# A change to a kernel

A Trainium2 kernel in raw Bass. Each change is traced through the code before it is run; then its result is given, and at the end why.

## The inputs

From the reference program:

~~~python
D_MODEL = 1024
BATCH = 1
SEQ = 256
DEPTH = 1
HEAD_DIM = 64
N_BRANCH = 4
BRANCH_WIDTH = D_MODEL // 2
SWA_HEADS = BRANCH_WIDTH // HEAD_DIM
SWA_KV_HEADS = SWA_HEADS // 4
SWA_WINDOW = 128
SWA_BLOCK = 128
CONV_CH = BRANCH_WIDTH
CONV_WIDTH = 31
FOX_HEADS = BRANCH_WIDTH // HEAD_DIM
FOX_QBLOCK = 128
FOX_FGATE_BIAS = 3.0
MOBA_HEADS = BRANCH_WIDTH // HEAD_DIM
MOBA_BLOCK = 256
MOBA_TOPK = 3
MOBA_QCHUNK = 128
D_FF = 2816
FFN_CONV_WIDTH = 3
REL_BUCKETS = 32
REL_MAX_DIST = 128
N_BIAS_HEADS = SWA_HEADS + MOBA_HEADS
EPS = 1e-6
NEG = -1e30
IN_SIZES = (
    SWA_HEADS * HEAD_DIM, SWA_KV_HEADS * HEAD_DIM, SWA_KV_HEADS * HEAD_DIM,
    2 * CONV_CH,
    FOX_HEADS * HEAD_DIM, FOX_HEADS * HEAD_DIM, FOX_HEADS * HEAD_DIM, FOX_HEADS,
    MOBA_HEADS * HEAD_DIM, MOBA_HEADS * HEAD_DIM, MOBA_HEADS * HEAD_DIM,
    N_BRANCH * D_MODEL,
)
D_IN = sum(IN_SIZES)
IN_SPLITS = tuple(int(s) for s in np.cumsum(IN_SIZES)[:-1])
CHUNK = 64
Q_BLOCK = 128
X_HEADS = 4
def setup_inputs(seed=0):
    out = dict(first_inputs(seed))
    for name, value in second_inputs(seed + 1).items():
        if name != "x":
            out[name + "_2"] = value
    return out
def setup_inputs(seed=0):
    import zlib
    import numpy as np
    out = dict(_drawn_inputs(seed))
    spreads = {}
    factors = {'sinks': 3.907,
     'lambda_k2_2': 3.256,
     'xattn_norm_g_2': 5.12,
     'mem_norm_g_2': 5.295,
     'b_gu_2': 47.185,
     'b_down_2': 54.216,
     'final_norm_g_2': 7.928,
     'ffn_norm_g_2': 6.332,
     'b_router_2': 8.0}
    for name, (base, spread) in spreads.items():
        noise = np.random.default_rng([zlib.crc32(name.encode()), seed]).standard_normal(out[name].shape)
        drawn = base * np.exp(spread * noise) if base else spread * noise
        out[name] = __import__('jax').numpy.asarray(drawn.astype(out[name].dtype))
    for name, factor in factors.items():
        out[name] = (out[name] * factor).astype(out[name].dtype)
    return out
~~~

## The kernel

This version passes the check below. Parts that the changes do not touch are left out, as marked.

~~~python
import math
from contextlib import ExitStack
import concourse.bass as bass
import numpy as np
from concourse import mybir
F32 = mybir.dt.float32
F32R = mybir.dt.float32r
I32 = mybir.dt.int32
ALU = mybir.AluOpType
ACT = mybir.ActivationFunctionType
AX = mybir.AxisListType
P = 128
S = 256
TT = S // P
D = 1024
KT = D // P
BR = D // 2
BT = BR // P
# ... lines 19 to 27 left out
EPS1, EPS2 = 1e-6, 1e-5
NEG = -1e30
DIFF_H, DIFF_V = 4, 128
# ... lines 31 to 95 left out
    where, at = {}, 0
# ... lines 97 to 112 left out
class Done:
    def __init__(self, handle, by=1):
        self.handle, self.by, self.count, self.at = handle, by, 0, {}
    def step(self, *name):
        self.count += self.by
        if name:
            self.at[name] = self.count
        return self.handle, self.by
    def mark(self, *name):
        self.at[name] = self.count
    def last(self):
        return self, self.count
# ... lines 125 to 127 left out
    def __init__(self, engine, passed=None):
        self.engine, self.passed = engine, dict(passed or {})
    def wait_ge(self, done, value):
        if self.passed.get(done, 0) < value:
            self.passed[done] = value
            self.engine.wait_ge(done.handle, value)
class Banks:
# ... lines 135 to 139 left out
    def take(self, q, name, place=0):
        b = self.idle.pop(place)
        for done, step in self.until[b]:
            q.wait_ge(*done[step])
        self.of[name] = b
    def give(self, name, *until):
        b = self.of[name]
        self.until[b] = until
        self.idle.append(b)
class Split:
    def __init__(self, hi, lo):
        self.hi, self.lo = hi, lo
    def __getitem__(self, where):
        return Split(self.hi[where], self.lo[where])
def tiles(ap, n):
    return ap.rearrange("p (n s) -> p n s", n=n)
def hybrid_moe_program(nc, a, out, const_cols):
    ctx = ExitStack()
    with ctx:
# ... lines 159 to 172 left out
        def at(name, col, n, parts=P, dt=F32):
            return nc.alloc_sbuf_tensor_at(name, [parts, n], dt, offset=BASE + 4 * col)[:, :]
# ... lines 175 to 177 left out
        CONST, COLS = 0, -(-n_const // 8) * 8
        X = COLS + 4 * P
        H = X + KT * S
        HH = H + KT * S
        RSTD = HH + KT * S
# ... lines 183 to 189 left out
        cols_sb = at("cols_sb", COLS, 4 * P)
# ... lines 191 to 193 left out
        hs = Split(tiles(rounded("h_hi", HH, KT * S), KT), tiles(rounded("h_lo", H, KT * S), KT))
        rstd, mean_sb = at("rstd", RSTD, S), at("mean", RSTD + S, S)
# ... lines 196 to 198 left out
        banks = Banks()
        def bank(name):
            return bank_t[banks.of.get(name, 0)]
        sm_at = [SML]
        def small(name, n, parts=P, dt=F32):
            col = sm_at[0]
            sm_at[0] += -(-n // 8) * 8
            assert sm_at[0] <= POSI
            return at(name, col, n, parts, dt)
# ... lines 208 to 210 left out
        ident, ones = C("ident"), C("ones")
# ... lines 212 to 222 left out
        col_at, n_rows = {}, []
# ... lines 224 to 230 left out
        def col(name, i=0):
            return cols_sb[:, col_at[name] + i:col_at[name] + i + 1]
        relb = small("relb", BIAS_H, BUCKETS + 1)
        bfg = small("bfg", 1, FOX_H)
        sinks, neg_sinks = small("sinks", SWA_H), small("neg_sinks", SWA_H)
        wfc = small("wfc", KT * FOX_H).rearrange("p (k n) -> p k n", k=KT)
        wfc_s = Split(small("wfc_hi", KT * FOX_H, dt=F32R).rearrange("p (k n) -> p k n", k=KT),
                      small("wfc_lo", KT * FOX_H, dt=F32R).rearrange("p (k n) -> p k n", k=KT))
        lams = small("lams", 4 * HD)
# ... lines 240 to 246 stand in the diff
        stats = [small(f"stat{i}", 6) for i in range(8)]
        lamv, lprod = small("lamv", 4), small("lprod", HD)
        xin = at("xin", AR, 2 * D).rearrange("p (t d) -> p t d", t=TT)
        rows_sb = at("rows_sb", AR + 2048, 4 * P)
        YT = AR + 2560
        yt = tiles(at("yt", YT, 16 * S), 16)
        GATE = YT + 16 * S
        gate = tiles(at("gate", GATE, 32 * S), 32)
# ... lines 255 to 309 left out
        ffs = Split(tiles(rounded("ff_hi", free[0], FT * S), FT), tiles(rounded("ff_lo", GATE, FT * S), FT))
        assert free[0] + FT * S <= MEM
        free[0] = GATE
        up, uq, uk = (tiles(area(n, BT * S), BT) for n in ("up", "uq", "uk"))
        uv = area("uv", TT * BR).rearrange("p (t n) -> p t n", t=TT)
        MIX = free[0]
        mix = tiles(area("mix", KT * S), KT)
        mix_s = Split(tiles(rounded("mix_hi", HH, KT * S), KT), tiles(rounded("mix_lo", MIX, KT * S), KT))
# ... lines 318 to 323 stand in the diff
        cq, co = memt, mix
        es = [at(f"es{i}", GATE + i * 512, 512) for i in range(2)]
# ... lines 326 to 328 left out
        x_tok = area("x_tok", TT * D).rearrange("p (t d) -> p t d", t=TT)
        HTOK = free[0]
        ht_hi, ht_lo = (tiles(rounded(n, HTOK + i * TT * D, TT * D), TT) for i, n in enumerate(("h_tok_hi", "h_tok_lo")))
# ... lines 332 to 392 left out
        def memory_unit(i):
            columns(("ckv", i), w_ckv, i * 256)
# ... lines 395 to 451 left out
        def after_all(q, point):
            for d in ENDS:
                q.wait_ge(*d[point])
# ... lines 455 to 460 left out
        NORM_BANK = "norm sums"
        PROD = {}
        for n in MIX_ORDER[1:]:
            for half in range(2):
# ... lines 465 to 470 stand in the diff
        T_PLACES = tbl[:, 800:800 + 4 * OVER].rearrange("p (t n) -> p t n", n=OVER)
        T_OWNERS = tbl[:, 864:864 + OVER]
        def stat_of(kind, n):
            return stats[2 * KINDS.index(kind) + n % 2]
        def dmap(head, m):
            return dscore[head] if m == 0 else dscore[DIFF_H + head % 2]
# ... lines 477 to 483 stand in the diff
                return e.matmul(o, lhs, rhs, start=start, stop=stop, skip_group_check=True)
            def thrice(o, lhs, rhs, start, stop):
# ... lines 486 to 488 left out
            def turn(name, src, ready, by):
                for i in range(4):
                    banks.take(q, (name, i))
                    b = bank((name, i))
                    q.wait_ge(*ready(i))
                    for j in range(2):
                        for t in range(TT):
                            last = e.transpose(b[:, j * S + t * P:j * S + (t + 1) * P],
                                               src[:, t, (2 * i + j) * P:(2 * i + j + 1) * P], ident)
                    last.then_inc(*pe.step(name, i))
                    banks.give((name, i), (by(i), (name, i)))
            def sums(norm, dst, i, last=False):
                if i == 0:
# ... lines 502 to 507 stand in the diff
                    m.then_inc(*pe.step("sums", norm))
                    banks.give((norm, "sums"), (act, ("root", norm)))
            def half_unit(name, src, ready, half):
                b = bank(name)
                w = Split(*(tiles(t, KT) for t in (parts_of(name).hi, parts_of(name).lo)))
# ... lines 513 to 519 left out
            def project(name, src, ready, until, between=None):
                banks.take(q, name)
                half_unit(name, src, ready, 0)
                if between is not None:
                    between()
                half_unit(name, src, ready, 1).then_inc(*pe.step(*name))
                banks.give(name, until)
# ... lines 527 to 541 left out
            def memory_unit(i, between=None):
                if i < 4:
                    project(("ckv", i), ms, lambda k: pool["mem split", k], (act, ("ckv", i)), between=between)
                else:
                    project_tokens(("ckv", i), ms, lambda k: pool["mem split", k], (act, ("ckv", i)), between=between)
# ... lines 547 to 654 left out
            def conv_norm(s):
                if s in (16, 17):
# ... lines 657 to 659 left out
                    q.wait_ge(*(dve["conv taps"], act["conv squares"])[s - 16])
# ... lines 661 to 664 left out
            for n in range(8):
# ... lines 666 to 674 left out
                last = n == 7
# ... lines 676 to 688 left out
            for n in MIX_ORDER:
                for half in range(2):
                    name = ("br", n, half)
                    w = Split(*(tiles(t, BT) for t in (parts_of(name).hi, parts_of(name).lo)))
                    for jj in range(2):
                        mixed = ("mix", n, half, jj)
                        banks.take(q, mixed)
                        for j in range(2):
                            for k in range(BT):
                                q.wait_ge(*pool["branch split", n, k // 2])
                                q.wait_ge(*dve["lo", name, 2 * k // BT])
# ... lines 700 to 702 left out
                        banks.give(mixed, (dve, mixed))
# ... lines 704 to 706 left out
                    step += 1
            pe.mark("branches end")
            memory_unit(0)
# ... lines 710 to 717 stand in the diff
            pe.mark("ff start")
            memory_unit(1)
            for i in range(FT):
                project(("up", i), hs, h_of("ln2_g"), (dve, ("ff conv", i)))
            for j in range(4):
                banks.take(q, ("acc", j))
            for i in range(FT // 2):
                w = Split(*(tiles(t, 2) for t in (parts_of(("down", i)).hi, parts_of(("down", i)).lo)))
                for kk in range(2):
                    f = 2 * i + kk
                    q.wait_ge(*dve["lo", ("down", i), kk])
                    q.wait_ge(*pool["ff split", f])
                    for d in range(KT):
                        m = thrice(bank(("acc", d // 2))[:, d % 2 * S:(d % 2 + 1) * S], w[:, kk, d * P:(d + 1) * P], ffs[:, f, :],
                                   f == 0 and d % 2 == 0, f == FT - 1)
# ... lines 733 to 743 stand in the diff
            def rotate(n, t, i, ready):
                name = ("rot", n, i)
                banks.take(q, name)
                q.wait_ge(*ready)
                matmul(bank(name)[:, 0:S], C("rot"), t[:, i, :], True, True).then_inc(*pe.step(*name))
                banks.give(name, (dve, name))
            for i in range(2):
# ... lines 751 to 756 stand in the diff
                    rotate("uk", uk, j, dve["uk", i])
            for i in range(2):
                project(("upool", i), hs, h_of("attn_g"), (act, ("upool", i)))
            for head in range(DIFF_H):
                for m in range(2):
                    name, r = ("dscores", head, m), slice(m * HD, (m + 1) * HD)
                    banks.take(q, name)
                    q.wait_ge(*dve["rotated", "uq", head])
                    q.wait_ge(*dve["rotated", "uk", head])
                    for c, qs, ks, cs in ((PARTS[0], slice(128, 256), slice(0, 256), slice(0, 256)),
                                          (PARTS[1], slice(0, 128), slice(0, 128), slice(128, 256))):
                        matmul(bank(name)[:, c], uq[r, head, qs], uk[r, head, ks], True, False)
                        last = matmul(bank(name)[:, c], ident, C("chunk1")[:, cs], False, True)
                    last.then_inc(*pe.step(*name))
# ... lines 771 to 792 left out
            def head_sums():
                for head in range(DIFF_H):
# ... lines 795 to 797 left out
                    matmul(bank(name)[:, 0:S], ones, rot_tmp[head], True, True).then_inc(*pe.step(*name))
                    banks.give(name, (act, ("droot", head)))
            memory_unit(5, between=head_sums)
            pe.mark("xattn start")
            def mix_ready(k):
                return dve["mix split", k]
            for i in (0, 1):
                banks.take(q, ("out2", i))
                half_unit(("out2", i), mix_s, mix_ready, 0)
# ... lines 807 to 817 stand in the diff
            for i in range(4):
                project(("cq", i), hs, h_of("xattn_g"), (act, ("cq", i)))
            def cross_scores(head):
                name = ("cscores", head)
                banks.take(q, name)
# ... lines 823 to 871 left out
            for k in range(KT):
                q.wait_ge(*dve["h", "ffn_g", k])
# ... lines 874 to 949 left out
            def down(q, n, u):
# ... lines 951 to 1123 left out
        def gpsimd_program(e):
            q = Waits(e)
            q.wait_ge(*dve["relb ones"])
# ... lines 1127 to 1152 left out
            def split_branch(n):
                for half in range(2):
                    cs = slice(BT * n + 2 * half, BT * n + 2 * half + 2)
# ... lines 1156 to 1161 stand in the diff
            step = 0
            for i, n in enumerate(MIX_ORDER):
                if i < 3:
                    split_branch(MIX_ORDER[i + 1])
                for half in range(2):
                    for jj in range(2):
                        d0 = half * 4 + 2 * jj
                        if 0 < i < 3:
# ... lines 1170 to 1172 left out
                            e.tensor_tensor(merged[:, d0:d0 + 2, :], merged[:, d0:d0 + 2, :], tiles(prod[PROD[n, half, jj]], 2),
# ... lines 1174 to 1176 left out
                            q.wait_ge(*act["mem hi", k])
                            e.tensor_tensor(ms.lo[:, k, :], memn[:, k, :], ms.hi[:, k, :], ALU.subtract).then_inc(
                                *pool.step("mem split", k))
# ... lines 1180 to 1185 stand in the diff
                e.tensor_copy(ffs.hi[:, i, :], ff[:, i, :]).then_inc(*pool.step("ff hi", i))
                q.wait_ge(*pool["ff hi", i])
                e.tensor_tensor(ffs.lo[:, i, :], ff[:, i, :], ffs.hi[:, i, :], ALU.subtract).then_inc(*pool.step("ff split", i))
# ... lines 1189 to 1197 stand in the diff
                q.wait_ge(*act["upool", g // 2])
                q.wait_ge(*pool.last())
                e.tensor_copy(two[0][:, 16:16 + S], u).then_inc(*pool.step())
                cur = 0
                for i in range(g + 1):
                    s, d = two[cur], two[1 - cur]
                    q.wait_ge(*pool.last())
# ... lines 1205 to 1207 left out
                q.wait_ge(*pool.last())
                e.tensor_scalar(o, s[:, 16:16 + S], 1.0 / win, None, ALU.mult).then_inc(*pool.step())
                q.wait_ge(*pool.last())
                e.tensor_tensor(o[:, 0:16], s[:, 16:32], C("invc")[:, g * 16:(g + 1) * 16], ALU.mult).then_inc(*pool.step())
# ... lines 1212 to 1217 stand in the diff
                for c in range(2):
                    for part in range(2):
                        r0 = (2 * c + part) * NE
# ... lines 1221 to 1226 stand in the diff
                    cs = slice(i * 512, (i + 1) * 512)
                    q.wait_ge(*act["bias hi", i])
                    if c:
# ... lines 1230 to 1232 left out
            after_all(q, "moe")
            e.dma_start(bdn, a["b_down_2"][0]).then_inc(*bdn_in.step("bdn"))
            q.wait_ge(*pool["bias lo", 1])
            for n in range(NE):
# ... lines 1237 to 1240 left out
                if n == NE // 2:
                    e.dma_start(fg_row, a["final_norm_g_2"].rearrange("(o n) -> o n", o=1).broadcast_to([P, D])).then_inc(
                        *fg_in.step("fg"))
        def scalar_program(e):
            q = Waits(e)
            split_done = [0]
            def af(o, i, f, **k):
                return e.activation(o, i, f, **k)
# ... lines 1249 to 1258 left out
            def sqrt_table():
                af(spare[0:1, 0:1], ones[0:1, 0:1], ACT.Sqrt).then_inc(*act.step())
            def evac(name, dst, src, step, scale=None):
                q.wait_ge(*pe[step])
                if scale is None:
                    af(dst, src, ACT.Copy).then_inc(*act.step(*name))
                else:
                    af(dst, src, ACT.Copy, scale=scale).then_inc(*act.step(*name))
            def two_of(name):
                return tiles(bank(name)[:, :], 2)
            def squares(norm, dst, src, i, ready):
                q.wait_ge(*ready)
                af(dst[:, 2 * i:2 * i + 2, :], src[:, 2 * i:2 * i + 2, :], ACT.Square, scale=D ** -0.5).then_inc(
                    *act.step("square", norm, i))
            def root(norm, eps, over):
                q.wait_ge(*pe["sums", norm])
                q.wait_ge(*dve["eps"])
                if over:
                    q.wait_ge(*dve["h", over, 7])
                af(rstd, bank((norm, "sums"))[:, 0:S], ACT.Sqrt, bias=eps_col[eps]).then_inc(*act.step("root", norm))
            def round_h(norm, dst=None):
                for k in range(KT):
                    q.wait_ge(*dve["h", norm, k])
                    af(hs.hi[:, k, :], h[:, k, :], ACT.Copy).then_inc(*act.step("h hi", norm, k))
            def memory_unit(i):
                name = ("ckv", i)
                ahead(name)
                if i < 4:
                    evac(name, ck[:, 2 * i:2 * i + 2, :], two_of(name), name)
                else:
                    evac(name, cv[:, :, (i - 4) * 256:(i - 3) * 256], two_of(name), name)
# ... lines 1290 to 1297 left out
            sqrt_table()
            for i in (1, 3):
                evac(("x", i), x[:, 2 * i:2 * i + 2, :], two_of(("x", i)), ("x", i))
            for i in (1, 3):
                squares("ln1_g", h, x, i, act["x", i])
# ... lines 1303 to 1308 stand in the diff
                q.wait_ge(*pe[name])
                if c >= 2:
                    q.wait_ge(*dve["glu", c - 2])
                af(th_conv[c % 2], two_of(name)[:, 1, :], ACT.Tanh, scale=0.5).then_inc(*act.step("conv tanh", c))
# ... lines 1313 to 1318 left out
            af(ez, ez, ACT.Exp, scale=-1.0).then_inc(*act.step())
            q.wait_ge(*act.last())
# ... lines 1321 to 1342 left out
            def gates(i):
# ... lines 1344 to 1347 left out
                for j in range(2):
                    af(gate[:, 2 * i + j, :], two_of(name)[:, j, :], ACT.Tanh, bias=half_b[:, 2 * i + j:2 * i + j + 1],
                       scale=0.5).then_inc(*act.step("gz", i))
            def conv_norm(s):
                if s == 16:
                    sqrt_table()
                    q.wait_ge(*dve["conv centred"])
                    af(conv_sq, conv, ACT.Square, scale=BR ** -0.5).then_inc(*act.step("conv squares"))
                elif s == 18:
                    q.wait_ge(*pe["conv variance"])
                    af(mean_sb, bank("conv variance")[:, 0:S], ACT.Sqrt, bias=eps_col[EPS1]).then_inc(*act.step("conv root"))
                elif 19 <= s < 23:
                    q.wait_ge(*dve["conv scaled", s - 19])
                    af(conv_sq[:, s - 19, :], conv[:, s - 19, :], ACT.Tanh, scale=0.5).then_inc(*act.step("conv silu", s - 19))
# ... lines 1362 to 1436 left out
            def ff_tanh(i):
# ... lines 1438 to 1440 left out
                af(th_ff[i % 2], uf[i % 3][:, 0, :], ACT.Tanh, scale=0.5).then_inc(*act.step("ff tanh", i))
            for i in range(FT):
# ... lines 1443 to 1448 left out
                for j in range(2):
                    f = j * FT + i
                    af(uf[i % 3][:, j, :], two_of(name)[:, j, :], ACT.Identity, bias=col("ffn_b", f), scale=col("tap2", f)).then_inc(
# ... lines 1452 to 1455 left out
            for i in range(FT // 2):
                ahead(("down", i))
                if i == 3:
                    q.wait_ge(*dve["lambda sums"])
                    af(lamv[:, 0:2], lamv[:, 0:2], ACT.Exp).then_inc(*act.step("lambda exp"))
# ... lines 1461 to 1487 stand in the diff
            for head in range(DIFF_H):
                for m in range(2):
# ... lines 1490 to 1503 left out
            for head in range(DIFF_H):
                q.wait_ge(*dve["dheads", head])
                af(rot_tmp[head], mix[:, BT + head, :], ACT.Square, scale=DIFF_V ** -0.5).then_inc(*act.step("dsquares", head))
            for g in range(BT):
# ... lines 1508 to 1510 left out
                af(mix_s.hi[:, g, :], mix[:, g, :], ACT.Copy).then_inc(*act.step("mix hi", g))
            for head in range(DIFF_H):
                q.wait_ge(*pe["dsquares", head])
                af(rot_tmp[head], bank(("dsquares", head))[:, 0:S], ACT.Sqrt, bias=eps_col[EPS2]).then_inc(*act.step("droot", head))
            evac(("ckv", 5), cv[:, :, 256:512], two_of(("ckv", 5)), ("ckv", 5))
            for head in range(DIFF_H):
                q.wait_ge(*dve["dheads normed", head])
                af(mix_s.hi[:, BT + head, :], mix[:, BT + head, :], ACT.Copy).then_inc(*act.step("mix hi", BT + head))
# ... lines 1519 to 1540 left out
            def round_co(head):
                q.wait_ge(*dve["cheads", head])
                af(mix_s.hi[:, 2 * head:2 * head + 2, :], co[:, 2 * head:2 * head + 2, :], ACT.Copy).then_inc(*act.step("co hi", head))
# ... lines 1544 to 1582 left out
            def weighted(q, n):
# ... lines 1584 to 1586 left out
                af(y_hi, b_down[:, :], ACT.Copy, scale=gate_s[:, n % 4:n % 4 + 1]).then_inc(*mine.step("y hi", n))
# ... lines 1588 to 1600 left out
            with e.If(e.value_load(flag_sb[0:1, 0:1], min_val=0, max_val=S) > 0):
                o = Waits(e, q.passed)
                for n in range(NE, NE + OVER):
                    o.wait_ge(*over_pe["pick", n])
                    af(xg[0][:, :, 0:CAP], tiles(b_pick[:, :], KT), ACT.Copy).then_inc(*over_act.step("xg", n))
# ... lines 1606 to 1610 left out
            for t in range(TT):
                q.wait_ge(*dve["sum", t])
                af(y_sb[:, t, :], x_tok[:, t, :], ACT.Square, accum_out=scal[:, 8 + t:9 + t], scale=D ** -0.5).then_inc(
                    *act.step("out squares", t))
            for t in range(TT):
                q.wait_ge(*act["out squares", t])
                af(scal[:, 8 + t:9 + t], scal[:, 8 + t:9 + t], ACT.Sqrt, bias=eps_col[EPS2]).then_inc(*act.step("out root", t))
        def vector_program(e):
            q = Waits(e)
            split_done = [0]
            def tt(o, i, j, op):
                return e.tensor_tensor(o, i, j, op)
            def ts(o, i, s1, op1, s2=None, op2=None):
                if op2 is None:
                    return e.tensor_scalar(o, i, s1, None, op1)
                return e.tensor_scalar(o, i, s1, s2, op1, op2)
            def stt(o, i, s, j, op1, op2):
                return e.scalar_tensor_tensor(out=o, in0=i, scalar=s, in1=j, op0=op1, op1=op2)
            def own():
                q.wait_ge(*dve.last())
            def ahead(name, more=2):
                for u in split_order[split_done[0]:split_at[name] + more + 1]:
                    split_done[0] += 1
                    hi, full, lo = high_r[split_at[u] % HIGHS], full_of(u), parts_of(u).lo
                    for half in range(2):
                        cs = slice(half * 1024, (half + 1) * 1024)
                        q.wait_ge(*act["hi", u, half])
                        tt(lo[:, cs], full[:, cs], hi[:, cs], ALU.subtract).then_inc(*dve.step("lo", u, half))
            def two_of(name):
                return tiles(bank(name)[:, :], 2)
            def evac(name, dst, src, step):
                q.wait_ge(*pe[step])
                e.tensor_copy(dst, src).then_inc(*dve.step(*name))
            def squares(norm, dst, src, i, ready):
# ... lines 1645 to 1658 stand in the diff
                            *dve.step("h split", norm, k - 2))
            def memory_unit(i):
                ahead(("ckv", i))
# ... lines 1662 to 1668 stand in the diff
            ahead(("ub", 0), 0)
            q.wait_ge(*pe["cols"])
            for t, r in enumerate(n_rows):
                e.tensor_copy(cols_sb[:, t * P:t * P + r], bank("cols")[:, t * P:t * P + r]).then_inc(*dve.step("cols"))
            own()
            ts(col("subln"), col("subln"), 1.0 - LAM_INIT, ALU.mult).then_inc(*dve.step())
# ... lines 1675 to 1680 stand in the diff
            q.wait_ge(*sinks_in["sinks"])
            ts(neg_sinks, sinks, -1.0, ALU.mult).then_inc(*dve.step())
            ts(half_b, cols_sb[:, col_at["b_gate"]:col_at["b_gate"] + 32], 0.5, ALU.mult).then_inc(*dve.step("half bias"))
            e.memset(glu[:, :, 0:PAD], 0.0).then_inc(*dve.step())
            for c in range(BT):
# ... lines 1686 to 1688 left out
                stt(glu[:, c, PAD:PAD + S], th_conv[c % 2], 1.0, two_of(name)[:, 0, :], ALU.add, ALU.mult).then_inc(
                    *dve.step("glu", c))
            def taps(s):
                for j in range(2 * s, min(2 * s + 2, CONV_W)):
                    for c in range(BT):
                        w = cols_sb[:, cw0 + j * BT + c:cw0 + j * BT + c + 1]
                        if j == 0:
                            own()
                            ts(conv[:, c, :], glu[:, c, 0:S], w, ALU.mult, col("conv_b", c), ALU.add).then_inc(*dve.step("tap", 0, c))
                        else:
                            q.wait_ge(*dve["tap", j - 1, c])
                            stt(conv[:, c, :], glu[:, c, j:j + S], w, conv[:, c, :], ALU.mult, ALU.add).then_inc(*dve.step("tap", j, c))
            def conv_step(s):
# ... lines 1702 to 1705 left out
                elif s == 16:
                    q.wait_ge(*pe["conv mean"])
                    ts(mean_sb, bank("conv mean")[:, 0:S], 1.0 / BR, ALU.mult).then_inc(*dve.step("conv mean"))
                    own()
                    tt(conv, conv, mean_sb.rearrange("p (o s) -> p o s", o=1).broadcast_to([P, BT, S]), ALU.subtract).then_inc(
                        *dve.step("conv centred"))
                elif s == 18:
                    q.wait_ge(*act["conv root"])
                    e.reciprocal(mean_sb, mean_sb).then_inc(*dve.step())
                elif s in (19, 20, 21, 22):
                    c = s - 19
                    if c == 0:
                        own()
                        tt(conv, conv, mean_sb.rearrange("p (o s) -> p o s", o=1).broadcast_to([P, BT, S]), ALU.mult).then_inc(
                            *dve.step())
                        own()
                    ts(conv[:, c, :], conv[:, c, :], col("conv_ln_g", c), ALU.mult, col("conv_ln_b", c), ALU.add).then_inc(
                        *dve.step("conv scaled", c))
                    q.wait_ge(*act["conv silu", c])
                    ts(conv[:, c, :], conv[:, c, :], 0.5, ALU.mult).then_inc(*dve.step())
                    own()
                    stt(yt[:, 4 + c, :], conv_sq[:, c, :], 1.0, conv[:, c, :], ALU.add, ALU.mult).then_inc(*dve.step("conv out", c))
# ... lines 1728 to 1732 left out
            tt(wfc_s.lo, wfc, wfc_s.hi, ALU.subtract).then_inc(*dve.step("wfc split"))
            q.wait_ge(*pe["forget"])
            q.wait_ge(*bfg_in["bfg"])
            ts(zz, bank("forget")[0:FOX_H, 0:S], bfg[:, 0:1], ALU.add).then_inc(*dve.step("forget"))
            own()
            stt(ez, zz, -1.0, zz, ALU.mult, ALU.max).then_inc(*dve.step("forget abs"))
# ... lines 1739 to 1844 left out
            def ff_product(i):
                t = uf[i % 3]
                q.wait_ge(*act["ff tanh", i])
                stt(th_ff[i % 2], th_ff[i % 2], 1.0, t[:, 0, :], ALU.add, ALU.mult).then_inc(*dve.step())
                own()
                tt(ff[:, i, :], th_ff[i % 2], t[:, 1, :], ALU.mult).then_inc(*dve.step("ff", i))
            for i in range(FT):
# ... lines 1852 to 1854 left out
                for lag, tap in ((1, "tap1"), (2, "tap0")):
                    if lag == 2:
                        own()
                    for j in range(2):
                        f = j * FT + i
                        stt(t[:, j, lag:S], two_of(name)[:, j, 0:S - lag], col(tap, f), t[:, j, lag:S], ALU.mult, ALU.add).then_inc(
# ... lines 1861 to 1864 left out
            for i in range(FT // 2):
                ahead(("down", i))
                if i == 1:
                    q.wait_ge(*lams_in["lams"])
                    for n in range(2):
                        own()
                        tt(lprod, lams[:, 2 * n * HD:(2 * n + 1) * HD], lams[:, (2 * n + 1) * HD:(2 * n + 2) * HD], ALU.mult).then_inc(
                            *dve.step())
                        own()
                        e.tensor_reduce(lamv[:, n:n + 1], lprod, AX.X, ALU.add).then_inc(*dve.step("lambda sums"))
# ... lines 1875 to 1877 left out
                    ts(posf, posf, C("freq"), ALU.mult).then_inc(*dve.step())
                    own()
                    magic = 1.5 * 2 ** 23
                    ts(turns, posf, 1.0 / (2 * math.pi), ALU.mult, magic, ALU.add).then_inc(*dve.step())
                    own()
                    ts(turns, turns, magic, ALU.subtract).then_inc(*dve.step())
                if i == 2:
# ... lines 1885 to 1887 left out
                    for c in (c1, c2, c3):
                        own()
                        stt(posf, turns, -c, posf, ALU.mult, ALU.add).then_inc(*dve.step("angles"))
                if i == 4:
                    q.wait_ge(*act["lambda exp"])
                    tt(lamv[:, 2:3], lamv[:, 0:1], lamv[:, 1:2], ALU.subtract).then_inc(*dve.step())
                    own()
                    ts(lamv[:, 2:3], lamv[:, 2:3], LAM_INIT, ALU.add).then_inc(*dve.step("lambda"))
                    q.wait_ge(*act["half sine"])
                    tt(cosine, cosine, cosine, ALU.mult).then_inc(*dve.step())
                    own()
                    ts(cosine, cosine, -2.0, ALU.mult, 1.0, ALU.add).then_inc(*dve.step("cosine"))
            for j in range(4):
# ... lines 1901 to 1914 stand in the diff
                q.wait_ge(*pe["rot", n, i])
                tt(t[:, i, :], t[:, i, :], cosine, ALU.mult).then_inc(*dve.step())
                if n == "uk":
                    q.wait_ge(*dve["rotated", "uq", i])
                tt(tmp_, bank(("rot", n, i))[:, 0:S], sine, ALU.mult).then_inc(*dve.step("rot", n, i))
                own()
                tt(t[:, i, :], t[:, i, :], tmp_, ALU.add).then_inc(*dve.step("rotated", n, i))
            q.wait_ge(*act["sine"])
            for i in range(2):
# ... lines 1924 to 1926 left out
                if i:
                    memory_unit(4)
                for j in (2 * i, 2 * i + 1):
                    rotate("uq", uq, j)
# ... lines 1931 to 1936 stand in the diff
            for head in range(DIFF_H):
                for m in range(2):
# ... lines 1939 to 1947 left out
                ts(s1, s1, lamv[:, 2:3], ALU.mult).then_inc(*dve.step())
                for i, c in enumerate(PARTS):
                    own()
                    ts(e1[:, c], e1[:, c], s1[:, i:i + 1], ALU.mult).then_inc(*dve.step())
                    own()
                    stt(e0[:, c], e0[:, c], s0[:, i:i + 1], e1[:, c], ALU.mult, ALU.subtract).then_inc(*dve.step("difference", head))
# ... lines 1954 to 1956 left out
            for g in range(BT):
                q.wait_ge(*pe["pools", g])
                ts(mix[:, g, :], bank(("pools", g))[:, 0:S], col("pool_scale", g), ALU.mult).then_inc(*dve.step("pools", g))
            for head in range(DIFF_H):
                evac(("dheads", head), mix[:, BT + head, :], bank(("dheads", head))[:, 0:S], ("dheads", head))
            for g in range(BT):
                q.wait_ge(*act["mix hi", g])
                tt(mix_s.lo[:, g, :], mix[:, g, :], mix_s.hi[:, g, :], ALU.subtract).then_inc(*dve.step("mix split", g))
            def low_head(head):
                k = BT + head
                q.wait_ge(*act["mix hi", k])
                tt(mix_s.lo[:, k, :], mix[:, k, :], mix_s.hi[:, k, :], ALU.subtract).then_inc(*dve.step("mix split", k))
            for head in range(DIFF_H):
# ... lines 1970 to 1972 left out
                stt(mix[:, BT + head, :], mix[:, BT + head, :], col("subln"), rot_tmp[head], ALU.mult, ALU.mult).then_inc(
# ... lines 1974 to 1985 left out
            def cross_softmax(head):
# ... lines 1987 to 1993 left out
                for t in range(TT):
                    ts(ex[:, t * S:(t + 1) * S], ex[:, t * S:(t + 1) * S], st[:, 2 + t:3 + t], ALU.mult).then_inc(
# ... lines 1996 to 2239 left out
~~~

## The check

Each version is built for the chip and then run in the instruction-level simulator with its race detector on. The run must end, and the outputs must be finite and agree with the reference within bounds. A version can fail by a data race, a semaphore race, a deadlock, NaN or inf, wrong values, a read of memory that it has not written, or a refusal by the build. The simulator fills memory that was never written with NaN and refuses most reads of bytes that still belong to an earlier tile.

## Change 1, to the kernel above

~~~diff
--- before.py
+++ after.py
@@ -240,7 +240,8 @@
         wrt = small("wrt", KT * NE).rearrange("p (k n) -> p k n", k=KT)
         brt = small("brt", NE)
         spare, half_b = small("spare", 1), small("half_b", 32)
-        eps_col = {EPS1: small("eps1", 1), EPS2: small("eps2", 1)}
+        eps_col = {EPS1: small("eps1", 1), EPS2: small("eps2", 1), EPS1 * EPS2: small("eps12", 1)}
+        gain12, gain_sq = small("gain12", KT), small("gain_sq", KT)
         FORGET = sm_at[0]
         fz = small("forget_z", 2 * S, FOX_H)
         zz, ez = fz[:, 0:S], fz[:, S:2 * S]
@@ -318,6 +319,8 @@
         pooled = tiles(area("pooled", BT * S), BT)
         dscore = [area(f"dscore{i}", 384) for i in range(DIFF_H + 2)]
         dprob = [area(f"dprob{i}", 384) for i in range(DIFF_H)]
+        assert (DIFF_H + 2) * 384 >= KT * S
+        x_sq = tiles(at("x_sq", MIX + (KT + BT) * S, KT * S), KT)
         assert free[0] <= AR + AREAS - 5 * SLOT
         two = [at(f"two{i}", AR + 2 * S + i * (16 + S), 16 + S) for i in range(2)]
         rot_tmp = [at(f"rot_tmp{i}", AR + (5 + i) * S, S) for i in range(4)]
@@ -465,6 +468,7 @@
                 for jj in range(2):
                     PROD[n, half, jj] = 2 * half + jj
         MEM_STEPS = ((0, 1), (2, 3), (4, 5), (6, 7), ())
+        ADDED = ("ln2_g", "xattn_g", "ffn_g")
         NORM_START = {"ln2_g": "ln2 start", "xattn_g": "xattn start", "ffn_g": "ffn start"}
         T_START, T_END = tbl[:, 192:224], tbl[:, 160:192]
         T_TURNED, T_OWNER = tbl[0:NE, 256:768], tbl[0:NE, 768:768 + OVER]
@@ -477,7 +481,7 @@
         def engines_of(n):
             return (pe, act, dve) if n < NE else (over_pe, over_act, over_dve)
         def sq_by(norm, i):
-            return act if i % 2 or norm in ("mem_g", "final_g", "attn_g") else dve
+            return act if i % 2 or norm in ("mem_g", "attn_g") else dve
         def tensor_program(e):
             q = Waits(e)
             def matmul(o, lhs, rhs, start, stop):
@@ -502,6 +506,8 @@
                     banks.take(q, (norm, "sums"))
                 b = bank((norm, "sums"))
                 q.wait_ge(*sq_by(norm, i)["square", norm, i])
+                if norm in ADDED:
+                    q.wait_ge(*pool["squares", norm])
                 for k in (2 * i, 2 * i + 1):
                     m = matmul(b[:, 0:S], ones, dst[:, k, :], k == 0, k == KT - 1)
                 if i == 3:
@@ -710,8 +716,7 @@
             def add_residual(w, src, ready, norm):
                 for i in range(4):
                     project((w, i), src, ready, (dve, ("residual", w, i)))
-                    if i:
-                        sums(norm, h, i - 1)
+                sums(norm, h, 0)
                 sums(norm, h, 3)
             pe.mark("ln2 start")
             add_residual("out", merged_s, lambda k: dve["merged split", k // 2], "ln2_g")
@@ -733,11 +738,8 @@
                 m.then_inc(*pe.step("down", i))
             for j in range(4):
                 banks.give(("acc", j), (dve, ("residual", "down", j)))
-            pe.mark("final start")
-            for i in range(4):
-                sums("final_g", h, i)
+            pe.mark("block2")
             memory_unit(2)
-            pe.mark("block2")
             for i in range(4):
                 sums("attn_g", h, i)
             memory_unit(3)
@@ -751,6 +753,10 @@
                 project(("uq", i), hs, h_of("attn_g"), (act, ("uq", i)))
                 project(("uk", i), hs, h_of("attn_g"), (dve, ("uk", i)))
                 if i:
+                    banks.take(q, ("final_g", "sums"))
+                    q.wait_ge(*pool["squares", "final_g"])
+                    matmul(bank(("final_g", "sums"))[:, 0:S], ones, x_sq[:, 0, :], True, True).then_inc(*pe.step("sums", "final_g"))
+                    banks.give(("final_g", "sums"), (act, ("root", "final_g")))
                     memory_unit(4)
                 for j in (2 * i, 2 * i + 1):
                     rotate("uq", uq, j, act["uq", i])
@@ -807,11 +813,9 @@
             for i in (0, 1):
                 half_unit(("out2", i), mix_s, mix_ready, 1).then_inc(*pe.step("out2", i))
                 banks.give(("out2", i), (dve, ("residual", "out2", i)))
+            project(("out2", 2), mix_s, mix_ready, (dve, ("residual", "out2", 2)))
+            project(("out2", 3), mix_s, mix_ready, (dve, ("residual", "out2", 3)))
             sums("xattn_g", h, 0)
-            project(("out2", 2), mix_s, mix_ready, (dve, ("residual", "out2", 2)))
-            sums("xattn_g", h, 1)
-            project(("out2", 3), mix_s, mix_ready, (dve, ("residual", "out2", 3)))
-            sums("xattn_g", h, 2)
             sums("xattn_g", h, 3)
             memory_unit(6)
             pe.mark("cross start")
@@ -1156,6 +1160,13 @@
                     q.wait_ge(*act["branch hi", n, half])
                     e.tensor_tensor(yt_s.lo[:, cs, :], yt[:, cs, :], yt_s.hi[:, cs, :], ALU.subtract).then_inc(
                         *pool.step("branch split", n, half))
+            def add_squares(norm):
+                for i in (1, 2):
+                    for j in (0, i):
+                        q.wait_ge(*(act if j % 2 else dve)["square", norm, j])
+                    q.wait_ge(*pool.last())
+                    e.tensor_tensor(h[:, 0:2, :], h[:, 0:2, :], h[:, 2 * i:2 * i + 2, :], ALU.add).then_inc(
+                        *pool.step("squares", norm))
             split_branch(MIX_ORDER[0])
             after_all(q, "attention end")
             e.dma_start(memx, a["mem_2"][0].rearrange("(t p) d -> p t d", p=P)).then_inc(*mem_in.step("mem"))
@@ -1180,6 +1191,7 @@
                     step += 1
             pool.mark("branches end")
             pool.mark("ln2 start")
+            add_squares("ln2_g")
             pool.mark("ff start")
             def ff_split(i):
                 q.wait_ge(*dve["ff", i])
@@ -1189,9 +1201,13 @@
             after_all(q, "ff start")
             for i in range(FT):
                 ff_split(i)
-            pool.mark("final start")
             pool.mark("block2")
             after_all(q, "block2")
+            q.wait_ge(*act["square", "final_g", 3])
+            for n in (4, 2, 1):
+                q.wait_ge(*pool.last())
+                e.tensor_tensor(x_sq[:, 0:n, :], x_sq[:, 0:n, :], x_sq[:, n:2 * n, :], ALU.add).then_inc(
+                    *pool.step("squares", "final_g"))
             q.wait_ge(*dve["pool zero"])
             for g, win in enumerate(POOL_W):
                 u, o = up[:, g, :], pooled[:, g, :]
@@ -1212,6 +1228,7 @@
                 q.wait_ge(*pool.last())
                 e.tensor_tensor(o, o, u, ALU.subtract).then_inc(*pool.step("pooled", g))
             pool.mark("xattn start")
+            add_squares("xattn_g")
             pool.mark("cross start")
             q.wait_ge(*pe["pools", BT - 1])
             for i in range(2):
@@ -1221,6 +1238,8 @@
                         e.dma_start(bias_in[i][r0:r0 + NE, :], a["b_gu_2"][0][:, i * D + c * 512:i * D + (c + 1) * 512]).then_inc(
                             *bias_landed.step("bias"))
             pool.mark("ffn start")
+            add_squares("ffn_g")
+            q.wait_ge(*pool["squares", "ffn_g"])
             for c in range(2):
                 rs = slice((2 * c + 1) * NE, (2 * c + 2) * NE)
                 for i in range(2):
@@ -1303,6 +1322,8 @@
             ahead(("ub", 0), 0)
             root("ln1_g", EPS1, None)
             round_h("ln1_g")
+            q.wait_ge(*dve["gain squares"])
+            af(gain_sq, gain_sq, ACT.Sqrt).then_inc(*act.step("gain root"))
             for c in range(BT):
                 name = ("ub", c)
                 ahead(name)
@@ -1461,27 +1482,26 @@
                     q.wait_ge(*dve["angles"])
                     af(sine, posf, ACT.Sin).then_inc(*act.step("sine"))
                     af(cosine, posf, ACT.Sin, scale=0.5).then_inc(*act.step("half sine"))
-            act.mark("final start")
-            after_all(q, "final start")
-            for i in range(4):
-                squares("final_g", h, x, i, dve["residual", "down", i])
-            sqrt_table()
-            root("final_g", EPS1, "ln2_g")
-            memory_unit(2)
             act.mark("block2")
             after_all(q, "block2")
+            sqrt_table()
             for i in range(4):
-                squares("attn_g", h, x, i, dve["h", "final_g", 2 * i + 1])
-            sqrt_table()
-            root("attn_g", EPS2, "final_g")
+                q.wait_ge(*dve["residual", "down", i])
+                for k in (2 * i, 2 * i + 1):
+                    af(h[:, k, :], x[:, k, :], ACT.Square, scale=gain_sq[:, k:k + 1]).then_inc(*act.step("square", "attn_g", i))
+            memory_unit(2)
+            root("attn_g", EPS1 * EPS2, "ln2_g")
             round_h("attn_g")
             memory_unit(3)
+            for i in range(4):
+                squares("final_g", x_sq, x, i, dve["residual", "down", i])
             for i in range(2):
                 ahead(("uq", i))
                 evac(("uq", i), uq[:, 2 * i:2 * i + 2, :], two_of(("uq", i)), ("uq", i), HD ** -0.5)
                 ahead(("uk", i))
                 if i:
                     memory_unit(4)
+            root("final_g", EPS1, "attn_g")
             for i in range(2):
                 ahead(("upool", i))
                 evac(("upool", i), up[:, 2 * i:2 * i + 2, :], two_of(("upool", i)), ("upool", i))
@@ -1645,14 +1665,14 @@
                 q.wait_ge(*ready)
                 stt(dst[:, 2 * i:2 * i + 2, :], src[:, 2 * i:2 * i + 2, :], 1.0 / D, src[:, 2 * i:2 * i + 2, :], ALU.mult,
                     ALU.mult).then_inc(*dve.step("square", norm, i))
-            def apply(norm, src, dst, lo=None, steps=None):
+            def apply(norm, src, dst, lo=None, steps=None, gain=None):
                 for k in range(KT + 2) if steps is None else steps:
                     if k == 0:
                         q.wait_ge(*act["root", norm])
                         e.reciprocal(rstd, rstd).then_inc(*dve.step("rstd", norm))
                         own()
                     if k < KT:
-                        stt(dst[:, k, :], src[:, k, :], col(norm, k), rstd, ALU.mult, ALU.mult).then_inc(*dve.step("h", norm, k))
+                        stt(dst[:, k, :], src[:, k, :], col(norm, k) if gain is None else gain[:, k:k + 1], rstd, ALU.mult, ALU.mult).then_inc(*dve.step("h", norm, k))
                     if lo is not None and k >= 2:
                         q.wait_ge(*act["h hi", norm, k - 2])
                         tt(lo[:, k - 2, :], dst[:, k - 2, :], hs.hi[:, k - 2, :], ALU.subtract).then_inc(
@@ -1662,7 +1682,7 @@
             e.memset(relb, 1.0).then_inc(*dve.step("relb ones"))
             for i in (0, 2):
                 evac(("x", i), x[:, 2 * i:2 * i + 2, :], two_of(("x", i)), ("x", i))
-            for eps in (EPS1, EPS2):
+            for eps in eps_col:
                 e.memset(eps_col[eps], eps).then_inc(*dve.step("eps"))
             for i in (0, 2):
                 squares("ln1_g", h, x, i, dve["x", i])
@@ -1675,6 +1695,11 @@
             ts(cols_sb[:, cw0:cw0 + CONV_W * BT], cols_sb[:, cw0:cw0 + CONV_W * BT], 0.5, ALU.mult).then_inc(*dve.step("cols scaled"))
             q.wait_ge(*act["x", 3])
             apply("ln1_g", x, h, hs.lo)
+            g1, g2 = (cols_sb[:, col_at[n]:col_at[n] + KT] for n in ("final_g", "attn_g"))
+            tt(gain12, g1, g2, ALU.mult).then_inc(*dve.step())
+            tt(gain_sq, g1, g1, ALU.mult).then_inc(*dve.step())
+            own()
+            ts(gain_sq, gain_sq, EPS2, ALU.add, 1.0 / D, ALU.mult).then_inc(*dve.step("gain squares"))
             for i in range(2):
                 q.wait_ge(*pe["diag"])
                 e.tensor_copy(diag_sb[i], bank(f"diag{i}")[0:(SWA_H, MOBA_H)[i], 0:TOEP]).then_inc(*dve.step("diag", i))
@@ -1901,14 +1926,10 @@
                 q.wait_ge(*pe["down", FT // 2 - 1])
                 stt(x[:, 2 * j:2 * j + 2, :], two_of(("acc", j)), 0.5, x[:, 2 * j:2 * j + 2, :], ALU.mult, ALU.add).then_inc(
                     *dve.step("residual", "down", j))
-            dve.mark("final start")
-            q.wait_ge(*act["square", "final_g", 3])
-            apply("final_g", x, x)
-            memory_unit(2)
             dve.mark("block2")
             after_all(q, "block2")
-            q.wait_ge(*act["square", "attn_g", 3])
-            apply("attn_g", x, h, hs.lo)
+            memory_unit(2)
+            apply("attn_g", x, h, hs.lo, gain=gain12)
             memory_unit(3)
             def rotate(n, t, i):
                 tmp_ = rot_tmp[i]
@@ -1931,6 +1952,8 @@
                     rotate("uk", uk, j)
             for i in range(2):
                 ahead(("upool", i))
+            q.wait_ge(*act["square", "final_g", 3])
+            apply("final_g", x, x)
             for t in two:
                 e.memset(t[:, 0:16], 0.0).then_inc(*dve.step("pool zero"))
             q.wait_ge(*dve["lambda"])
~~~

### Trace

1. The diff, in order.
   - New `small` columns: eps12, gain12, gain_sq.
   - `x_sq` laid at `MIX + (KT+BT)*S`; `ADDED` is new; `sq_by` loses final_g.
   - `sums` also waits on pool; `add_residual` and out2 call `sums` only for 0 and 3.
   - PE drops the four final_g sums, moves its block2 mark, and adds one final_g matmul between uk 1 and ckv 4.
   - Pool gains `add_squares` for three norms and a fold of `x_sq`.
   - ACT gains the root of gain_sq, computes the attn_g squares from raw x, then the final_g squares, and takes the final_g root later.
   - DVE builds the gains, applies attn_g with gain12, and applies final_g later.

2. Is the fused norm the same function? With y = x·g1·r1 and 1/r1² = mean(x²)+EPS1, the second norm is x·g1·g2 / sqrt(mean(x²g1²) + EPS2·(mean(x²)+EPS1)). That equals sqrt(mean(x²(g1²+EPS2)) + EPS1·EPS2). The code forms `ts(gain_sq, gain_sq, EPS2, ALU.add, 1.0 / D, ALU.mult)`, takes its Sqrt, and uses it as the scale inside Square; the bias is `eps_col[EPS1 * EPS2]`. The loop `for eps in eps_col` writes that third column, and `root` waits for dve["eps"], the last of the three. The algebra closes.

3. Are the gains written before use? DVE writes gain12 and gain_sq after the ln1 apply; cols_sb came earlier on DVE and `own()` calls follow it. ACT waits for dve["gain squares"] before its in-place Sqrt. DVE's ln1 apply needs "h hi", which `round_h` issues before that wait, so no cycle forms. Hundreds of instructions later ACT reads gain_sq as a [P,1] scale. `act.mark("block2")` then `after_all(q, "block2")` stands between, and pe and dve progress also depends on later ACT steps. A per-partition pointer scale is legal for ACTIVATE.

4. Partial sums. `add_squares`, i=1: waits dve square 0 and act square 1, then h[0:2] += h[2:4]. i=2: waits dve square 2 and `pool.last()`, then h[0:2] += h[4:6]. The name "squares" keeps the second count. PE `sums(norm,h,0)` uses k=0,1 with start at k=0; `sums(norm,h,3)` uses k=6,7 after act square 3 with stop at k=7. All eight slices count once. The bank is taken at i=0 and given at i=3, so both ends still run.

5. Could DVE's apply overwrite h while pool still reads it? Apply waits for act root, root waits for pe sums, and PE waited for pool's second add. The chain covers pool's reads of h[2:6] and its writes of h[0:2].

6. Can pool's new waits lock? For xattn_g pool has already finished all four "pooled" groups, which PE needs for out2; nothing printed before the xattn squares needs the bias DMAs that follow. For ln2_g pool has finished its branch work. For ffn_g pool waits before "bias lo"; the mark "ffn start" precedes the add, so an engine waiting on that mark is not held by it. The ACT lines for "bias hi" are left out; the printed code shows no need for bias lo before the ffn squares.

7. Where is `x_sq`? GATE holds up, uq, uk, uv (4096 columns), mix 2048, pooled 1024, so it starts at GATE+7168, exactly on dscore[0]; six dscore tiles are 2304 columns against 2048. Block 1's gate, th_ff and ff_hi users are behind block2, which ACT waits for. Pool folds 4, 2, 1 with `pool.last()` between, after act square final_g 3. PE reads slice 0 after the third fold. The dscore tiles take data from PE dscores matmuls, issued later on PE, which completes matmuls in program order as the Trainium skill's TensorE page states. The overlay closes in both directions on what is printed.

8. PE banks around the final matmul. From uq0 the takes are uq0, uk0, four rotations, uq1, uk1, final: nine. With eight banks in FIFO order final takes uq0's bank, freed by act uq 0. The next takes are ckv4, four rotations and two upool, all on other banks; the eighth take, the first dscores, meets act root final_g. ACT reaches that root after ckv 4, which PE issues without needing it. No cycle.

9. DVE's wait for root final_g: ACT needs pe final (which needs pool, which needs ACT squares issued before uq) and dve h attn_g 7. DVE has passed that and waits only after all rotations and `ahead(("upool", i))`. That `ahead` needs ACT's high parts, issued after the root, and the root does not need them. Pool's fold precedes its wait for "pool zero", which DVE now issues after the apply. The order is consistent.

10. rstd and x. root final_g overwrites rstd after dve h attn_g 7. The xattn root's printed lines are missing, but it must follow pe sums xattn, which follow pool and DVE squares issued after the final_g apply, so rstd is free then. `apply("final_g", x, x)` writes x after the root, hence after pool's fold of all ACT squares of x; the attn_g squares are earlier still on ACT. Residual out2 comes later on DVE, past several `own()` waits. The attn_g apply reads x after residual down 3, covered by the square-to-root chain.

11. Removed waits: `after_all(q, "final start")` guarded ACT's write to h; block2 now does so, with PE's mark after the last down matmul and pool's after ff split. h and hs.lo readers of block 1 are behind it. memory_unit 2 keeps its place in split order: ckv 2 then ckv 3.

12. Space: three names of one, eight and eight columns take 24 columns, 96 bytes, bounded by `assert sm_at[0] <= POSI`, whose slack is not printed. Growth is small.

13. The riskiest new access is the `x_sq` overlay on dscore; PE's final matmul ahead of dscores closes it. The small-column assert and the left-out bias lines remain unseen. The forecast is that the version runs and agrees with the reference.

Verdict before the run: it passes the check (chance of passing: 80 in 100).

### Result

The version passed the check. It also gave the right result on a Trainium2 chip.

## Why change 1 passed

A near version failed with a data race:

~~~text
RaceCondition: Serialization hazard (Pool instruction with Q7 core 2 reading SBUF partitions 32-47 then Pool instruction with Q7 core 0 reading SBUF partitions 32-47): the earlier instruction is Pool instruction #162 and engine Pool is only synchronized with Pool instructions through #161 when the current instruction issues; two Q7 cores both reading, or both writing, the same 16 SBUF partitions at the same time can corrupt data and hang the Pool engine (seen on trn2 hardware). Make the Pool engine wait for the earlier instruction's completion before it issues the current one.
Earlier instruction:
[cut]
~~~

From that version to this one:

~~~diff
--- before.py
+++ after.py
@@ -1240,4 +1240,5 @@
             pool.mark("ffn start")
             add_squares("ffn_g")
+            q.wait_ge(*pool["squares", "ffn_g"])
             for c in range(2):
                 rs = slice((2 * c + 1) * NE, (2 * c + 2) * NE)
~~~

The change could most easily have broken where the Pool engine goes from `add_squares("ffn_g")` to the bias loop. The adds work on `h[:, 0:2, :]` over all 128 partitions, so Q7 core 2 handles partitions 32-47. The loop that follows uses `rs = slice((2 * c + 1) * NE, (2 * c + 2) * NE)`. Its Pool instruction is left out and `NE` is not printed, but a start at partition 32 (c = 0, `NE` = 32) fits the message. Cores count from the operand's start, so core 0 then takes partitions 32-47.

Inside `add_squares`, `q.wait_ge(*pool.last())` orders the second add after the first, but nothing there waits for the second. That fits Pool being synchronized only through #161 while #162, likely the second add, is still open.

The near version differs by one line, `q.wait_ge(*pool["squares", "ffn_g"])`. The name keeps the count of the second add, so with this line Pool waits for that add before the bias instructions, and the reported pair is ordered.

The rule that two cores must not read the same 16 partitions at once comes from the message. The Trainium skill's GPSIMD page states the basis: consecutive Pool instructions are no barrier between cores. The pass in the simulator and the right result on the chip are separate findings; no chip run of the near version is shown.

The trace in hindsight. No step asked how the Q7 cores divide partitions, so the real risk went unexamined. Step 6 looked at the ffn_g wait only for a lock: "pool waits before "bias lo"". Step 13's "The riskiest new access is the `x_sq` overlay on dscore" is false: the near run places the danger at the last ffn_g add and the next Pool instruction, closed by `q.wait_ge(*pool["squares", "ffn_g"])`.

The counts in steps 4, 7, 8 and 12 hold when recounted. Steps 6, 10 and 12 rested in part on left-out lines (the ACT lines for "bias hi", the xattn root, `POSI`). Steps 7 and 8 also did, through the unprinted `area` helper and the bank set-up. The pass settles those doubts for this run.

To carry over. When full-height Pool work is added ahead of a Pool instruction that starts at another partition, check for a wait that covers the last added instruction too, or an explicit drain, since different Q7 cores may then touch the same 16 partitions.
